# A change to a kernel

A Trainium2 kernel in Tile. Each change is traced through the code before it is run; then its result is given, and at the end why.

## The inputs

From the reference program:

~~~python
D_MODEL = 1024
BATCH = 1
SEQ = 256
DEPTH = 1
D_MIX = D_MODEL
D_CONV = D_MIX // 2
CONV_GROUPS = 8
D_GLA = D_MIX - D_CONV
GLA_HEADS = 4
HEAD_V = D_GLA // GLA_HEADS
HEAD_K = HEAD_V // 2
D_GLA_K = GLA_HEADS * HEAD_K
GATE_RANK = 16
GATE_NORMALIZER = 16.0
CHUNK = 64
D_FF = 2816
CONV_WIDTH = 3
EPS = 1e-6
SPLIT_SIZES = (D_CONV, D_CONV, D_CONV,
               D_GLA_K, D_GLA_K, D_GLA, D_GLA,
               GATE_RANK, GATE_RANK)
D_IN = sum(SPLIT_SIZES)
QBLK = 128
P_DIM = 256
MLA_HEADS = 8
Q_LORA = 256
KV_LORA = 128
NOPE_D = 64
ROPE_D = 32
V_D = 64
ROPE_THETA = 10000.0
ML_HEADS = 4
ML_HD = 128
ML_W = ML_HEADS * ML_HD
CONV_K = 4
MIX_W = MLA_HEADS * V_D + ML_W
IN_W = Q_LORA + KV_LORA + ROPE_D + ML_W + ML_W + ML_HEADS + ML_HEADS
N_GROUPS = 4
EXPERTS_PER_GROUP = 8
N_EXPERTS = N_GROUPS * EXPERTS_PER_GROUP
TOP_K = 2
D_EXPERT = 256
MOE_BLK = 128
_drawn_inputs = setup_inputs
def setup_inputs(seed=0):
    out = dict(first_inputs(seed))
    for name, value in second_inputs(seed + 1).items():
        if name != "x":
            out[name + "_2"] = value
    return out
def setup_inputs(seed=0):
    import zlib
    import numpy as np
    out = dict(_drawn_inputs(seed))
    spreads = {}
    factors = {'gate_bias_fwd': 2.871,
     'gate_bias_bwd': 2.804,
     'q_norm_g_2': 8.0,
     'kv_norm_g_2': 7.984,
     'conv_b_2': 3.882,
     'b_igate_2': 64.0,
     'mh_norm_g_2': 13.791,
     'ml_skip_2': 24.863,
     'b_router_group_2': 64.0,
     'b_router_expert_2': 42.057,
     'norm_ple_g_2': 64.0,
     'norm_ffn_g_2': 6.189}
    for name, (base, spread) in spreads.items():
        noise = np.random.default_rng([zlib.crc32(name.encode()), seed]).standard_normal(out[name].shape)
        drawn = base * np.exp(spread * noise) if base else spread * noise
        out[name] = jnp.asarray(drawn.astype(out[name].dtype))
    for name, factor in factors.items():
        out[name] = (out[name] * factor).astype(out[name].dtype)
    return out
~~~

## The kernel

This version passes the check below. Parts that the changes do not touch are left out, as marked.

~~~python
import itertools
import math
from contextlib import ExitStack
import numpy as np
import concourse.bass as bass
import concourse.tile as tile
from concourse import mybir
FT = mybir.dt.float32
FR = mybir.dt.float32r
BF = mybir.dt.bfloat16
I32 = mybir.dt.int32
U32 = mybir.dt.uint32
AF = mybir.ActivationFunctionType
OP = mybir.AluOpType
AX = mybir.AxisListType
PSUM = bass.MemoryType.PSUM
T = 256
D = 1024
KT = 8
FF = 22
EPS = 1e-6
QUADS = (4, 6, 8, 10, 12, 14)
BLOCKS = [(4, 6), (0, 1), (2, 3), (8, 10), (12, 14)]
UNITS = [g for b in BLOCKS for g in b]
SPARE = 6
AFTER = UNITS[UNITS.index(SPARE) + 1]
COLS = {}
def _col_layout():
    at = 0
# ... lines 30 to 36 stand in the diff
NCOL = _col_layout()
WARM = 10
class Act:
    SETS = {AF.Exp: "natural_log_exp_and_others", AF.Ln: "natural_log_exp_and_others", AF.Silu: "silu_and_others",
            AF.Tanh: "silu_and_others", AF.Sin: "silu_and_others"}
# ... lines 42 to 44 left out
        self.now, self.users, self.load, self.block = None, [], None, None
# ... lines 46 to 48 left out
    def table(self, name):
        b = self.tc.nc.cur_bb
        if b is not self.block:
# ... lines 52 to 57 left out
    def activation(self, out, in_, func, **kw):
        name = self.SETS.get(func)
        if name:
            self.table(name)
        i = self.eng.activation(out, in_, func, **kw)
        if name:
            if self.load is not None:
                self.order(i.ins, self.load)
            self.users.append(i.ins)
        return i
class Kern:
    def __init__(self, ctx, tc, I, out, dump=None):
        self.ctx, self.tc, self.I, self.out, self.dump = ctx, tc, I, out, dump
        self.keep = None
        self.nc = tc.nc
        self.V, self.A, self.PE, self.SP, self.G = self.nc.vector, Act(tc), self.nc.tensor, self.nc.sync, self.nc.gpsimd
    def col(self, name, i=0, rows=slice(None)):
        at, n = COLS[name]
        return self.cols[rows, at + i:at + i + 1]
    def split(self, hl, src, scale=None, eng=None):
        h, l = hl if isinstance(hl, tuple) else (hl[:, 0], hl[:, 1])
        if scale is None:
            a = self.A.activation(h, src, AF.Copy)
            v = (eng or self.V).tensor_tensor(l, src, h.bitcast(FT), op=OP.subtract)
        else:
            a = self.A.activation(h, src, AF.Copy, scale=scale)
            v = self.V.scalar_tensor_tensor(l, src, scale, h.bitcast(FT), op0=OP.mult, op1=OP.subtract)
# ... lines 85 to 87 left out
    def mm3(self, ps, wH, wL, xH, xL, first, last):
        self.mm(ps, wH, xH, first, False)
        self.mm(ps, wH, xL, False, False)
        self.mm(ps, wL, xH, False, last)
    def mm(self, ps, lhsT, rhs, first=True, last=True):
        return self.kept(self.PE.matmul(ps, lhsT, rhs, start=first, stop=last, skip_group_check=True))
    def warm(self, n, ps=None):
        ps = ps or self.bank()
# ... lines 96 to 98 left out
    def kept(self, i):
        if self.keep:
            if self.keep is not True:
                self.A.order(i.ins, self.keep.ins)
            self.keep = i
        return i
    def rsqrt(self, out, src):
        self.A.activation(out, src, AF.Ln, bias=self.epsc[:, 0:1])
        self.A.activation(out, out, AF.Exp, scale=-0.5)
    def acc(self, name="acc"):
        return self.pp.tile([128, 512], FT, name=name, tag="acc", bufs=4)
    def bank(self, name="mm"):
        return self.pp.tile([128, 512], FT, name=name, tag="mm", bufs=4)
# ... lines 112 to 132 left out
    def _prep(self, eng=None):
        u = self.n_prep
        pg, i = self.where[u]
        while pg not in self.raw_t:
# ... lines 137 to 153 left out
    def pump(self, after=(), most=4, eng=None, ahead=3):
# ... lines 155 to 161 left out
        bank = bank or self.bank
        ps = [bank(), bank()]
# ... lines 164 to 179 left out
    def rows_product(self, acc, hls, acts, first, last):
        for b in range(4):
            for i, (hl, a) in enumerate(zip(hls, acts)):
                for s in range(2):
                    ms = slice((2 * b + s) * 128, (2 * b + s + 1) * 128)
                    self.mm3(acc[b][:, s * T:(s + 1) * T], hl[:, 0, ms], hl[:, 1, ms], a[:, 0], a[:, 1],
                             first and i == 0 and s == 0, last and i == len(hls) - 1)
    def run(self):
        tc, ctx = self.tc, self.ctx
        self.const = ctx.enter_context(tc.tile_pool(name="const", bufs=1))
# ... lines 190 to 199 left out
        self.lp = ctx.enter_context(tc.tile_pool(name="long", bufs=1, reuse_waits="tile"))
        with tc.tile_pool(name="b1", bufs=1) as self.b1:
# ... lines 202 to 212 left out
    def consts(self):
        V, G, c = self.V, self.G, self.const
        jp = self.bm.tile([128, 128], I32, name="jp")
        G.iota(jp, pattern=[[1, 128]], base=0, channel_multiplier=-1)
        self.ident = c.tile([128, 128], FT, name="ident")
        V.tensor_scalar(self.ident, jp, 0, None, op0=OP.is_equal)
        self.ident1 = self.bm.tile([128, 128], FT, name="ident1")
        V.tensor_scalar(self.ident1, self.ident, 1.0, None, op0=OP.add)
        self.upper = self.bm.tile([128, 128], I32, name="upper")
# ... lines 222 to 230 stand in the diff
        I, b1, c, bm = self.I, self.b1, self.const, self.bm
        mm, mm3, col = self.mm, self.mm3, self.col
        self.cols = c.tile([128, NCOL], FT, name="cols")
        xT = self.xT = c.tile([128, KT, T], FT, name="xT", tag="c8")
        self.onb = c.tile([128, 128], BF, name="onb")
# ... lines 236 to 242 left out
        A.dma_start(self.cols, I["cols"])
        self._load()
        SP.dma_start(*self.first_page[0])
        SP.dma_start(lr_raw, I["w_lr"])
        SP.dma_start(*self.first_page[1])
        for j in range(1, 4):
            if j == 2:
                SP.dma_start(*self.first_page[2])
# ... lines 251 to 257 stand in the diff
        G.memset(self.epsc[:, 1:2], 1.0)
        xHL = self.two("xHL", [128, KT, T])
        sq = b1.tile([128, KT, T], FT, name="sq", tag="w8", bufs=3)
        lrw = bm.tile([128, 2, KT, 32], FR, name="lrw")
        self.split(lrw, lr_raw)
        for kt in range(KT):
            self.split((xHL[0][:, kt], xHL[1][:, kt]), xT[:, kt], col("g_mix", kt))
# ... lines 265 to 277 left out
        rb_b2 = rb[:, None, :].to_broadcast([128, 2, T])
        rb2_b2 = rb2[:, None, :].to_broadcast([128, 2, T])
# ... lines 280 to 293 left out
        V.scalar_tensor_tensor(q, pq, 0.125, rb_b2, op0=OP.mult, op1=OP.mult)
        V.tensor_tensor(k, pk, rb_b2, op=OP.mult)
        V.tensor_tensor(rb2, rb, rb, op=OP.mult)
# ... lines 297 to 305 left out
        for s in range(4):
            src = ppre[s // 2][:, (s % 2) * T:(s % 2 + 1) * T]
            A.activation(e[:, s], src, AF.Abs, bias=col("gate_bias", s))
            V.tensor_scalar(mn[:, s], src, col("gate_bias", s), 0.0, op0=OP.add, op1=OP.min)
        A.activation(e, e, AF.Exp, scale=-1.0)
        A.activation(e, e, AF.Ln, bias=self.epsc[:, 1:2])
# ... lines 312 to 324 left out
        A.activation(en, cmf, AF.Exp, scale=-1.0 / 16)
        A.activation(ep, cmf, AF.Exp, scale=1.0 / 16)
        A.activation(fac, fac, AF.Exp, scale=1.0 / 16)
# ... lines 328 to 349 left out
        for g, pg in enumerate(self.strips()):
            V.tensor_tensor(sgo[:, 2 * g:2 * g + 2], pg, rb_b2, op=OP.mult)
        ps = [[self.acc() for r in range(2)] for d in range(2)]
        at = bm.tile([128, 2, 2, 2, 128], FT, name="at")
# ... lines 354 to 360 left out
        pt = self.bank()
# ... lines 362 to 403 left out
        V.tensor_tensor(gcr, pc, rb2_b2, op=OP.mult)
        V.tensor_tensor(u0, pv_, gcr, op=OP.mult)
# ... lines 406 to 432 left out
        V.tensor_tensor(gcr, pc, rb2_b2, op=OP.mult)
        pv_, pb = self.strips()
        V.tensor_tensor(u1, pv_, gcr, op=OP.mult)
# ... lines 436 to 438 left out
        acc = [self.acc() for _ in range(4)]
# ... lines 440 to 452 left out
    def boundary(self, acc, xT, g_post, g_next, xHL, fill):
        V, A, b1, mm, col = self.V, self.A, self.b1, self.mm, self.col
        sq = b1.tile([128, KT, T], FT, name="sqy", tag="w8", bufs=3)
        y = b1.tile([128, KT, T], FT, name="yg", tag="w8", bufs=3)
        ps = self.bank()
# ... lines 458 to 472 left out
        before = {}
        def seq(eng, i):
            if eng in before:
                A.order(i.ins, before[eng].ins)
            before[eng] = i
# ... lines 478 to 517 left out
        ps = self.bank()
        before = self.last_mm
        self.A.order(self.mm(ps[:, 0:T], self.onesD, self.sq[:, 0]).ins, before.ins)
        self.rsqrt(out, ps[:, 0:T])
    def feed_forward(self):
        V, A, b1, col, tc = self.V, self.A, self.b1, self.col, self.tc
# ... lines 524 to 528 left out
        acc = [self.acc() for _ in range(4)]
        NG = FF // 2
        aHL = {}
        for n in range(NG + 1):
            for m in {NG - 2: (NG - 2, NG - 1), NG - 1: (), NG: ()}.get(n, (n,)):
                pg = self.strips()
# ... lines 535 to 578 left out
    def consts2(self, ff, done):
        V, A, G, SP, c, b2c, I, col = self.V, self.A, self.G, self.SP, self.const, self.b2c, self.I, self.col
        def memset(out, value):
            A.order(G.memset(out, value).ins, self.folded.ins)
        self.w_m = b2c.tile([128, 3, 4, 128], FT, name="w_m")
        SP.dma_start(self.w_m, I["w_m"])
        self.wr = c.tile([128, KT, 36], FT, name="wr")
# ... lines 586 to 588 left out
        at = COLS["g_moe"][0]
# ... lines 590 to 598 left out
        V.tensor_scalar(ang[r], ang[r], col("rope", 0, r), None, op0=OP.mult)
        V.tensor_scalar(kk[r], ang[r], 1.0 / (2 * math.pi), col("rope", 1, r), op0=OP.mult, op1=OP.add)
        V.tensor_scalar(kk[r], kk[r], 12582912.0, None, op0=OP.add)
# ... lines 602 to 604 left out
        V.tensor_scalar(ang[r], ang[r], col("rope", 2, r), 3.1415925, op0=OP.add, op1=OP.min)
        V.tensor_scalar(ang[r], ang[r], -3.1415925, None, op0=OP.max)
        A.activation(cs[r], ang[r], AF.Sin)
        V.tensor_scalar(cs[r], cs[r], col("rope", 3, r), None, op0=OP.mult)
        tri = self.tri = b2c.tile([128, 384], FT, name="tri")
        memset(tri, 0.0)
        for a0 in (0, 256):
            G.affine_select(out=tri[:, a0:a0 + 128], in_=tri[:, a0:a0 + 128], pattern=[[1, 128]], base=0,
                            channel_multiplier=-1, compare_op=OP.is_ge, fill=1e30)
# ... lines 614 to 631 left out
    def ple(self, n, pHL):
        hl = self.take().rearrange("p a (k n) -> p a k n", k=2)
        ns = slice(n * 512, (n + 1) * 512)
# ... lines 635 to 642 left out
    def block2(self):
        tc = self.tc
        V, A, G, PE, SP = self.V, self.A, self.G, self.PE, self.SP
        mm, mm3, col = self.mm, self.mm3, self.col
        lp = self.lp
        ring = self.ctx.enter_context(tc.tile_pool(name="ring0", bufs=1, reuse_waits="tile"))
        self.first = {j: ring.tile([128, 2048], FT, name="pg", tag=f"pg{j}") for j in (15, 16)}
# ... lines 650 to 662 left out
        first_pt = [b2.tile([128, 384], FT, name="pt", tag="pt", bufs=3)]
# ... lines 664 to 672 left out
        V.tensor_tensor(fz[g], pmi[g, 0], r3[g], op=OP.mult)
# ... lines 674 to 676 left out
        A.activation(fe[g], fz[g], AF.Abs, bias=col("gate_if", 1, g))
        A.activation(fe[g], fe[g], AF.Exp, scale=-1.0)
        A.activation(fe[g], fe[g], AF.Ln, bias=self.epsc[g, 1:2])
# ... lines 680 to 694 left out
            V.tensor_scalar(fz[g], fz[g], col("gate_if", 1, g), 0.0, op0=OP.add, op1=OP.min)
            V.tensor_tensor_scan(out=bb[g], data0=fz[g], data1=fe[g], initial=0.0, op0=OP.add, op1=OP.subtract)
            V.scalar_tensor_tensor(rows[g, 0], iz[g], col("gate_if", 0, g), bb[g], op0=OP.add, op1=OP.subtract)
# ... lines 698 to 709 left out
        for b, ps in enumerate(self.strips(lambda kt: compressed() if kt == 4 else None, bank=self.acc)):
# ... lines 711 to 719 left out
        for b, ps in enumerate(pz):
            V.tensor_tensor(sz[:, 2 * b:2 * b + 2], ps, r3b, op=OP.mult)
        hl = self.take()
        for h in range(4):
            ps = self.bank()
            for s in range(2):
                ws = slice((2 * h + s) * 64, (2 * h + s + 1) * 64)
# ... lines 727 to 770 left out
        def attend(hp, p0, p1):
            po = self.acc()
            for s in range(2):
# ... lines 774 to 778 left out
                pt = first_pt.pop() if first_pt else b2.tile([128, 384], FT, name="pt", tag="pt", bufs=3)
# ... lines 780 to 784 left out
                hs = slice(h * 64, (h + 1) * 64)
# ... lines 786 to 892 left out
        ring = self.ctx.enter_context(tc.tile_pool(name="ring", bufs=1, reuse_waits="tile"))
        self.first.update({j: ring.tile([128, 2048], FT, name="pg", tag=f"pg{j}") for j in range(13)})
        self.rings.update({j: ring for j in range(13)})
        self.load_pages(self.slots.index("raw", 3))
        acc = [[self.acc() for n in range(2)] for t in range(2)]
# ... lines 898 to 902 left out
        def part(t, n, kts, c0=0, c1=512):
            ts, ns = slice(t * 128, (t + 1) * 128), slice(n * 512 + c0, n * 512 + c1)
# ... lines 905 to 934 left out
        seq = self.seq
# ... lines 936 to 957 left out
    def seq(self, e, i, n=None):
        for j in [i] if n is None else itertools.islice(i, n):
            if e in self.seqs:
                self.A.order(j.ins, self.seqs[e].ins)
            self.seqs[e] = j
    def x3_init(self, ps):
        self.x3_ps = ps
        self.x3 = self.const.tile([128, 2, D], FT, name="x3", tag="c8")
        self.x3T = self.lp.tile([128, 2, KT, 128], FT, name="x3T", tag="hlB1")
        self.ss = self.lp.tile([128, 5], FT, name="ss")
        self.r4 = self.lp.tile([128, 2], FT, name="r4")
# ... lines 969 to 975 left out
    def x3_squares(self, t, n, junk):
        return self.A.activation(junk[:, 4 * n:4 * n + 4].rearrange("p k m -> p (k m)"), self.x3_ps[t][n], AF.Square,
                                 accum_out=self.ss[:, 2 * t + n:2 * t + n + 1])
# ... lines 979 to 986 left out
    def x3_columns(self, t, n, k0=0, k1=4, pt=None):
        pt = pt or self.bank()
# ... lines 989 to 998 left out
    slots = ["hlB0", 15, 16, 0, "raw", 3, 1, 2, 4, 5, 6, 12, 11, 9, 7, 8, 10, "raw", "raw", "hlA0", "hlA1", 13, "hlB1"]
    NS = len(slots)
    def page_init(self):
        self.n_page, self.last_page = 0, None
        self.order, self.done, self.tiles = [], set(), {}
# ... lines 1004 to 1006 left out
        for g in UNITS:
            up = [k for j in range(4) for k in self.places(g, j)]
            self.todo += down + up if g == AFTER else up + down
# ... lines 1010 to 1013 left out
    def places(g, j):
        return [(g, j), (g + 1, j)] if g in QUADS else [(g, j)]
    def page(self, src, dt=FT):
        j = self.slots[self.n_page % self.NS]
# ... lines 1018 to 1022 left out
        else:
            t = self.first.pop(j, None) or self.rings[j].tile([128, 2048], dt, name="pg", tag=f"pg{j}")
        if src is not None:
            i = self.SP.dma_start(t if len(src.shape) == 2 else t.rearrange("p (e n) -> p e n", e=2), src)
            if self.last_page is not None:
# ... lines 1028 to 1030 left out
    def load_pages(self, n=None):
        if n is None:
            n = self.NS + next((i for i, k in enumerate(self.order) if k not in self.done), len(self.order))
        while self.todo and self.n_page < n:
            g, j = k = self.todo.pop(0)
# ... lines 1036 to 1042 left out
        V = self.V
        yi = pool.tile([128, n], I32, name="rs_i", tag="rs_i", bufs=2)
        t = pool.tile([128, n], FT, name="rs_t", tag="rs_t", bufs=2)
        V.tensor_scalar(yi, x.bitcast(I32), 1, None, op0=OP.logical_shift_right)
# ... lines 1047 to 1053 left out
    def moe(self):
        tc, lp = self.tc, self.lp
        V, A, G, PE, I = self.V, self.A, self.G, self.PE, self.I
        mm, col, seq = self.mm, self.col, self.seq
        ctx = self.ctx
        self.rings[13] = ctx.enter_context(tc.tile_pool(name="ring2", bufs=1, reuse_waits="tile"))
        self.first[13] = self.rings[13].tile([128, 2048], FT, name="pg", tag="pg13")
        mp = self.mp = ctx.enter_context(tc.tile_pool(name="moe", bufs=1, side="right", reuse_waits="tile"))
        pages, load_pages = self.epages, self.load_pages
# ... lines 1063 to 1069 stand in the diff
        ics = [places(0, 512 * UNITS[0])]
        ie = mp.tile([1, 32], BF, name="ie")
        G.iota(ie, pattern=[[256, 32]], base=0, channel_multiplier=0, allow_small_or_imprecise_dtypes=True)
        ig = mp.tile([128, 8], FT, name="ig")
        G.iota(ig, pattern=[[1024, 8]], base=0, channel_multiplier=0, allow_small_or_imprecise_dtypes=True)
        upb, onb = self.upb, self.onb
        x3, r4 = self.x3, self.r4
# ... lines 1077 to 1083 stand in the diff
            yield V.scalar_tensor_tensor(gh[:, t], ic, c1, gh[:, t], op0=OP.is_equal, op1=OP.add)
        prk = self.logits[1]
        def ranks(t):
            at = prk[:, 64 + 32 * t:96 + 32 * t]
            mm(at, onb[0:1], ie, True, False)
# ... lines 1089 to 1092 left out
        def codes(t):
            for n in range(2):
                yield V.scalar_tensor_tensor(jo[:, t, n], self.routed[t][0][:, n], 1.0, prk[:, 64 + 32 * t:96 + 32 * t],
                                             op0=OP.mult, op1=OP.mult, accum_out=cw[:, n, t:t + 1])
            yield from one_hot(ics[0], gh0, t, cw[:, 0, t:t + 1], cw[:, 1, t:t + 1])
        ghs, xgs = {0: gh0}, {}
        gps = {}
        def gather_mm(b, k2, t):
            gh = ghs[b]
            ps = gps.get((b, k2)) or gps.setdefault((b, k2), self.bank())
            for k in range(2):
                kt = 2 * k2 + k
                mm(ps[:, k * T:(k + 1) * T], x3[:, t, kt * 128:(kt + 1) * 128], gh[:, t], t + k == 0, t == 1)
        def gather(b, k2, pin=lambda e, i: None):
            if b not in xgs:
                xgs[b] = [mp.tile([128, KT, 128], FT, name="xg", tag="xg", bufs=2) for _ in range(2)]
            xg = xgs[b]
# ... lines 1110 to 1112 left out
            ps = gps.pop((b, k2))
            for k in range(2):
                kt = 2 * k2 + k
                pin(A, A.activation(xg[0][:, kt], ps[:, k * T:k * T + 128], AF.Copy, scale=col("g_moe", kt)))
            for k in range(2):
# ... lines 1118 to 1123 stand in the diff
            seq(V, steps, 1)
            seq(V, one, 1)
        gps[0, 0] = self.warm(7)
        for k2 in range(2):
            gather_mm(0, k2, 0)
# ... lines 1129 to 1136 left out
        counts = mp.tile([1, 34], I32, name="counts")
        most = rt[0][:, 0:2]
        seq(V, V.tensor_copy(counts[:, 0:32], pmx[0:1]))
        seq(V, V.tensor_reduce(most[:, 0:1], pmx, axis=AX.X, op=OP.max))
        seq(V, V.tensor_reduce(most[:, 1:2], pmx[:, 2 * QUADS[0]:2 * QUADS[0] + 4 * len(QUADS)], axis=AX.X, op=OP.max))
        pu = self.bank()
        gather(0, 0, seq)
        gather(0, 1, seq)
        gather(0, 2)
        for t in range(2):
            seq(A, A.activation(rt[t][:, 4:8], rt[t][:, 4:8], AF.Exp, accum_out=rt[t][:, 8:9]))
            seq(A, A.activation(rt[t][:, 3:4], rt[t][:, 3:4], AF.Exp))
# ... lines 1149 to 1182 stand in the diff
                return [(slice(32 * i, 32 * i + 32), g + i // 2, i % 2) for i in range(4)]
            return [(slice(64 * e, 64 * e + 64), g, e) for e in range(2)]
        def up(g, ps=None, kts=range(KT)):
            at = UNITS.index(g)
            xg = xgs[at // 2][at % 2]
            ps = ps or self.bank()
            for kt in kts:
                for es, pg, e in experts(g):
                    mm(ps[es], xg[:, kt, es], pages[pg, kt // 2][:, e, kt % 2], kt == 0, kt == KT - 1)
# ... lines 1192 to 1201 stand in the diff
            for f in range(2):
                self.kept(PE.transpose(ps[:, f * 128:(f + 1) * 128], a[:, f * 128:(f + 1) * 128], self.ident))
            at = mp.tile([128, 2, 128], FT, name="eat", tag="eat")
# ... lines 1205 to 1211 stand in the diff
                if g == UNITS[-1]:
                    self.warm(6, ps)
                ns = slice(n * 512, (n + 1) * 512)
                for f in range(2):
# ... lines 1216 to 1230 stand in the diff
        up(UNITS[0], pu, range(4))
        self.keep = None
        gather(0, 3)
# ... lines 1234 to 1275 stand in the diff
            self.keep = None
# ... lines 1277 to 1287 stand in the diff
        scatter(UNITS[-1])
        self.tail(acc, wpg)
    def route(self, t, scr):
        V, pw = self.V, self.pw
        lg, gl, eq, lm, other, rt, s = (scr[:, a:b] for a, b in ((0, 32), (32, 36), (36, 68), (68, 100), (164, 168),
# ... lines 1293 to 1295 left out
        yield V.scalar_tensor_tensor(scr[:, 0:36], self.logits[t][:, 0:36], self.r4[:, t:t + 1], self.br, op0=OP.mult,
                                     op1=OP.add)
        def first(out, x, m, compare):
            n = x.shape[-1]
            yield V.tensor_reduce(m, x, axis=AX.X, op=OP.max)
            yield V.scalar_tensor_tensor(eq[:, 0:n], x, m, pw[:, 0:n], op0=OP.is_equal, op1=OP.mult, accum_out=s)
            yield V.tensor_scalar(out, eq[:, 0:n], 2.0, s, op0=OP.mult, op1=compare)
        yield from first(other, gl, rt[:, 0:1], OP.is_le)
        yield V.scalar_tensor_tensor(lm.rearrange("p (g e) -> p g e", g=4), other[:, :, None].to_broadcast([128, 4, 8]),
                                     -1e30, lg.rearrange("p (g e) -> p g e", g=4), op0=OP.mult, op1=OP.add)
        yield from first(oh[:, 0], lm, rt[:, 1:2], OP.is_gt)
        yield V.scalar_tensor_tensor(lm, oh[:, 0], -3e30, lm, op0=OP.mult, op1=OP.add)
        yield from first(oh[:, 1], lm, rt[:, 2:3], OP.is_gt)
# ... lines 1309 to 1331 stand in the diff
                for j in range(6):
                    G.dma_start(pg[j // 2][:, (j % 2) * 1024:(j % 2 + 1) * 1024],
# ... lines 1334 to 1341 stand in the diff
                    ps = self.bank()
                    ks = slice(kt * 128, (kt + 1) * 128)
                    for t in range(2):
                        mm(ps[:, 0:NS], self.x3[:, t, ks], gh[:, t], t == 0, t == 1)
                    V.tensor_scalar(xg[:, kt], ps[:, 0:NS], col("g_moe", kt), None, op0=OP.mult)
                for q in range(chunks):
                    ps = self.bank()
                    for kt in range(KT):
# ... lines 1350 to 1369 stand in the diff
                    at = mp.tile([128, 2, n], FT, name="eato", tag="eat")
                    V.tensor_copy(at, pt[:, 0:2 * n].rearrange("p (f s) -> p f s", f=2))
                    y = mp.tile([128, D], FT, name="yo", tag="y")
                    w = pg[2].rearrange("p (h f c) -> p h f c", h=2, f=2)
                    for h in range(2):
                        hs = slice(h * 512, (h + 1) * 512)
# ... lines 1376 to 1382 stand in the diff
            V.tensor_scalar(ids, ids, 256.0, None, op0=OP.add)
    def tail(self, acc, wpg):
        lp, mp = self.lp, self.mp
        V, A, PE, SP, I = self.V, self.A, self.PE, self.SP, self.I
        gf = mp.tile([128, D], FT, name="gf", tag="xg", bufs=2)
        SP.dma_start(gf, self.bcast_rows(I["g_final"], D))
        last = dict(zip("AV", self.last))
        def seq(e, i):
            A.order(i.ins, last[e].ins)
            last[e] = i
            return i
        def split(hl, src, scale=None):
            for e, i in zip("AV", self.split(hl, src, scale)):
                seq(e, i)
        hls = [self.page(None, FR).rearrange("p (a n) -> p a n", a=2) for _ in range(KT)]
        def weight(kt):
            split(hls[kt], wpg[kt // 2][:, (kt % 2) * 1024:(kt % 2 + 1) * 1024], self.col("g_ple", kt))
        x4 = self.page(None).rearrange("p (t n) -> p t n", t=2)
        if self.dump == "x4":
            for t in range(2):
                for n in range(2):
                    V.tensor_copy(x4[:, t, n * 512:(n + 1) * 512], acc[t][n])
            SP.dma_start(self.out, x4)
# ... lines 1406 to 1412 stand in the diff
            ps = self.bank()
            for k in range(4):
                kt = 4 * n + k
                PE.transpose(ps[:, k * 128:(k + 1) * 128], x4[:, t, kt * 128:(kt + 1) * 128], self.ident)
            split(xHL[t][:, :, half[n]], ps)
        def product(ps, t, ns, kt):
            ks = slice(kt * 128, (kt + 1) * 128)
            self.mm3(ps, xHL[t][:, 0, ks], xHL[t][:, 1, ks], hls[kt][:, 0, ns], hls[kt][:, 1, ns], kt == 0, kt == KT - 1)
        seq("V", V.tensor_copy(x4[:, 0, half[0]], acc[0][0]))
        weight(0)
        seq("A", A.activation(x4[:, 0, half[1]], acc[0][1], AF.Copy))
# ... lines 1424 to 1426 left out
        def squares(t):
            for n in range(2):
                seq("A", A.activation(tmp[:, n], x4[:, t, half[n]], AF.Square, accum_out=ss[:, 2 * t + n:2 * t + n + 1]))
        for kt in range(KT):
            if kt == 4:
                seq("V", V.tensor_copy(x4[:, 1, half[0]], acc[1][0]))
                seq("A", A.activation(x4[:, 1, half[1]], acc[1][1], AF.Copy))
# ... lines 1434 to 1443 left out
        for t in range(2):
# ... lines 1445 to 1447 left out
            self.rsqrt_col(mp, r5[:, t:t + 1], s1, 1)
        out = self.page(None).rearrange("p (t n) -> p t n", t=2)
        s6 = mp.tile([128, 4], FT, name="s6")
        r6 = mp.tile([128, 2], FT, name="r6")
        turn = iter((0, 1) * 3)
        def piece(ps, t, ns):
            th = tmp[:, next(turn), 0:ns.stop - ns.start]
            seq("A", A.activation(th, ps, AF.Tanh, scale=r5[:, t:t + 1]))
            seq("V", V.scalar_tensor_tensor(th, th, 1.0, self.pl[:, t, ns], op0=OP.add, op1=OP.mult))
            seq("V", V.tensor_tensor(x4[:, t, ns], x4[:, t, ns], th, op=OP.add))
            return th
        def gain(eng, t, ns):
            eng.tensor_tensor(x4[:, t, ns], x4[:, t, ns], gf[:, ns], op=OP.mult)
        for n in range(2):
            th = piece(ps0[n], 0, half[n])
            A.activation(th, x4[:, 0, half[n]], AF.Square, accum_out=s6[:, n:n + 1])
        V.tensor_tensor(s6[:, 0:1], s6[:, 0:1], s6[:, 1:2], op=OP.add)
        V.tensor_scalar(s6[:, 0:1], s6[:, 0:1], 1.0 / D, EPS, op0=OP.mult, op1=OP.add)
        self.rsqrt_col(mp, r6[:, 0:1], s6[:, 0:1], 1)
        for n in range(2):
            gain(self.G, 0, half[n])
        cuts = [slice(0, 512), slice(512, 768), slice(768, 1024)]
        for i, ns in enumerate(cuts):
            ps = self.bank()[:, 0:ns.stop - ns.start]
# ... lines 1472 to 1476 left out
            else:
                seq("V", V.scalar_tensor_tensor(th, x4[:, 1, ns], 1.0, x4[:, 1, ns], op0=OP.mult, op1=OP.mult,
                                                accum_out=s6[:, 1 + i:2 + i]))
            if i < 2:
                gain(self.G, 1, ns)
# ... lines 1482 to 1487 left out
        A.activation(r6[:, 1:2], s6[:, 3:4], AF.Ln, bias=s6[:, 1:2], scale=1.0 / D)
        A.activation(r6[:, 1:2], r6[:, 1:2], AF.Exp, scale=-0.5)
        gain(V, 1, cuts[2])
        A.activation(out[:, 1, half[0]], x4[:, 1, half[0]], AF.Copy, scale=r6[:, 1:2])
# ... lines 1492 to 1494 left out
def _strip(w, cols):
    k = w.shape[0] // 128
    return w[:, cols].reshape(k, 128, -1).transpose(1, 0, 2)
def _unit(a):
    return np.ascontiguousarray(a).reshape(128, 1024)
def _pages(units):
    assert len(units) % 2 == 0
    u = np.stack(units).reshape(len(units) // 2, 2, 128, 1024).transpose(0, 2, 1, 3)
    return np.ascontiguousarray(u).reshape(len(units) // 2, 128, 2048)
def layout(x):
    f = np.float32
    g = {k: np.asarray(v) for k, v in x.items()}
    A = {}
    A["xT"] = np.ascontiguousarray(g["x"][0].T.reshape(8, 128, T).transpose(1, 0, 2))
    cols = np.zeros((128, NCOL), f)
    def put(name, a):
        at, n = COLS[name]
        a = np.asarray(a, f)
        cols[:a.shape[1], at:at + n] = a.reshape(n, -1).T
# ... lines 1514 to 1518 left out
    put("gate_bias", np.concatenate([g["gate_bias_fwd"].reshape(2, 128), g["gate_bias_bwd"].reshape(2, 128)]))
# ... lines 1520 to 1528 left out
    put("g_moe", g["norm_ffn_g_2"].reshape(8, 128))
    put("g_ple", g["norm_ple_g_2"].reshape(8, 128))
    at = COLS["gate_if"][0]
    cols[32:36, at] = g["b_igate_2"][0]
    cols[32:36, at + 1] = g["b_fgate_2"][0]
    at = COLS["rope"][0]
    inv = (f(1) / np.power(f(10000.0), np.arange(0, 32, 2, dtype=f) / f(32))).astype(f)
    cols[64:128, at] = np.tile(inv, 4)
    cols[64:96, at + 1] = 0.25
    cols[64:96, at + 2] = math.pi / 2
# ... lines 1539 to 1550 stand in the diff
    A["w_lr"] = np.ascontiguousarray(_strip(w_in, ar(3072, 3104)))
    up = np.zeros((32, 512), f)
    up[0:16, 0:256] = g["gate_up_fwd"][0]
    up[16:32, 256:512] = g["gate_up_bwd"][0]
    A["gate_up"] = up
    units = []
    def four(w, starts):
        c4 = _strip(w, np.concatenate([ar(at, at + 128) for at in starts]))
# ... lines 1559 to 1580 left out
    A["pos"] = np.ascontiguousarray(g["positions_2"][0])
    w = g["w_in_2"][0]
    sw = np.concatenate([ar(16, 32), ar(0, 16)])
    misc = np.zeros((1024, 128), f)
# ... lines 1585 to 1589 left out
    four(np.concatenate([misc, w[:, 256:384], w[:, 0:256]], 1), (0, 128, 256, 384))
# ... lines 1591 to 1593 left out
    units.append(_unit(np.concatenate([w[:, :, :64].reshape(128, 512), w[:, :, 64:].reshape(128, 512)], 1)))
    w = g["w_uq_2"][0].reshape(2, 128, 8, 96).transpose(1, 2, 0, 3)
    w = np.concatenate([w, w[..., 64 + sw]], -1)
    for h in range(2):
        units.append(_unit(w[:, 4 * h:4 * h + 4]))
    units.append(np.zeros((128, 1024), f))
# ... lines 1600 to 1602 left out
    A["w_m"] = np.ascontiguousarray(np.stack([g["w_mq_2"][0], g["w_mk_2"][0], g["w_mv_2"][0]]).transpose(2, 0, 1, 3))
    A["pT"] = np.ascontiguousarray(g["p_2"][0, 0].T.reshape(2, 128, T).transpose(1, 0, 2))
    wr = np.concatenate([g["w_router_expert_2"][0], g["w_router_group_2"][0]], 1)
    A["w_r"] = np.ascontiguousarray(_strip(wr, ar(36)))
    A["b_r"] = np.concatenate([g["b_router_expert_2"][0], g["b_router_group_2"][0]])
    gu = np.concatenate([g["w_gate_e_2"][0], g["w_up_e_2"][0]], -1).reshape(32, 4, 2, 128, 512).transpose(0, 1, 3, 2, 4)
# ... lines 1609 to 1628 left out
~~~

## The check

Each version is built for the chip and then run in the instruction-level simulator with its race detector on. The run must end, and the outputs must be finite and agree with the reference within bounds. A version can fail by a data race, a semaphore race, a deadlock, NaN or inf, wrong values, a read of memory that it has not written, or a refusal by the build. The simulator fills memory that was never written with NaN and refuses most reads of bytes that still belong to an earlier tile. Tile gives a tile its slot at its first write; tiles of one tag take their slots in the order in which the code first writes them, while other ready work may be reordered; a deadlock over slots is found when the kernel is built.

## Change 1, to the kernel above

~~~diff
--- before.py
+++ after.py
@@ -30,7 +30,7 @@
     for name, n in (("g_mix", 8), ("g_mix_post", 8), ("g_ffn", 8), ("g_ffn_post", 8), ("conv_a", 12),
                     ("gate_bias", 4), ("head_norm", 1), ("conv_ffn", 132), ("g_mix2", 8), ("g_q", 2),
                     ("g_kv", 1), ("conv_w", 16), ("conv_b", 4), ("mh_norm", 4), ("ml_skip", 4),
-                    ("g_moe", 8), ("g_ple", 8), ("gate_if", 2), ("rope", 4), ("slot", 16)):
+                    ("g_moe", 8), ("g_ple", 8), ("gate_if", 2), ("rope", 4)):
         COLS[name] = (at, n)
         at += n
     return at
@@ -222,9 +222,6 @@
         V.tensor_scalar(self.upper, jp, 0, None, op0=OP.is_gt)
         self.upb = c.tile([128, 128], BF, name="upb")
         V.tensor_scalar(self.upb, jp, 0, None, op0=OP.is_gt)
-        self.ones = c.tile([128, 128], FT, name="ones")
-        G.memset(self.ones, 1.0)
-        self.onesh = c.tile([128, 128], FT, name="onesh")
         G.memset(self.onesh, 1.0 / 128)
     def mixer(self, bm_cm):
         V, A, G, PE, SP = self.V, self.A, self.G, self.PE, self.SP
@@ -251,7 +248,8 @@
             SP.dma_start(xT[:, 2 * j:2 * j + 2], I["xT"][:, 2 * j:2 * j + 2])
         self._load()
         self._load()
-        self.onesD = c.tile([128, 128], FT, name="onesD")
+        ones = c.tile([128, 2, 128], FT, name="ones", tag="ones")
+        self.onesD, self.onesh = ones[:, 0], ones[:, 1]
         G.memset(self.onesD, 1.0 / D)
         self.epsc = c.tile([128, 2], FT, name="epsc")
         G.memset(self.epsc[:, 0:1], EPS)
@@ -1063,7 +1061,7 @@
         load_pages(self.NS - 2)
         def places(b, base=0):
             n = 32 if BLOCKS[b][0] in QUADS else 64
-            ic = mp.tile([128, T], FT, name="ic", tag="ic")
+            ic = self.const.tile([128, T], FT, name="ic", tag="ones")
             G.iota(ic.rearrange("p (e r) -> p e r", r=n), pattern=[[256, T // n], [1, n]], base=base, channel_multiplier=0,
                    allow_small_or_imprecise_dtypes=True)
             return ic
@@ -1077,7 +1075,7 @@
         scr = mp.tile([128, 308], FT, name="scr", tag="y")
         jo = scr[:, 0:128].rearrange("p (t n e) -> p t n e", t=2, n=2)
         pk = self.pk
-        cw = mp.tile([128, 5, 2], FT, name="cw")
+        cw = mp.tile([128, 4, 2], FT, name="cw")
         gh0 = mp.tile([128, 2, T], FT, name="gh", tag="gh")
         def one_hot(ic, gh, t, c0, c1):
             yield V.tensor_scalar(gh[:, t], ic, c0, None, op0=OP.is_equal)
@@ -1118,6 +1116,10 @@
                 kt = 2 * k2 + k
                 pin(V, V.tensor_scalar(xg[1][:, kt], ps[:, k * T + 128:(k + 1) * T], col("g_moe", kt), None, op0=OP.mult))
         self.keep = True
+        for t in range(2):
+            for n in range(2):
+                ns = slice(n * 512, n * 512 + 512)
+                seq(A, A.activation(x3[:, t, ns], x3[:, t, ns], AF.Copy, scale=r4[:, t:t + 1]))
         ranks(0)
         steps, one = self.route(1, scr[:, 128:308]), codes(0)
         for _ in range(4):
@@ -1149,34 +1151,35 @@
             seq(V, V.scalar_tensor_tensor(rt[t][:, 8:9], rt[t][:, 3:4], 1.0, rt[t][:, 8:9], op0=OP.add, op1=OP.mult))
             V.reciprocal(cw[:, 2, t:t + 1], rt[t][:, 8:9])
             V.tensor_tensor(cw[:, 3, t:t + 1], cw[:, 2, t:t + 1], rt[t][:, 3:4], op=OP.mult)
-        V.tensor_copy(cw[:, 4], r4)
         V.scalar_tensor_tensor(most[:, 1:2], most[:, 1:2], 32.0, most[:, 0:1], op0=OP.add, op1=OP.max)
         V.tensor_copy(counts[:, 32:34], most[0:1])
         cg = mp.tile([128, 2, 2, 8], FT, name="cg")
         load_pages(self.NS)
         acc = self.x3_ps
         gts = {}
+        def code(b, n, t):
+            at = BLOCKS[b][0] // 2
+            return cg[:, n, t, at:at + 1] if b else cw[:, n, t:t + 1]
         def gather_prep(b):
-            gh = mp.tile([128, 2, T], FT, name="gh", tag="gh")
+            ghs[b] = mp.tile([128, 2, T], FT, name="gh", tag="gh")
             if b == 1 or (BLOCKS[b][0] in QUADS) != (BLOCKS[b - 1][0] in QUADS):
                 ics.append(places(b))
-            at = BLOCKS[b][0] // 2
             for t in range(2):
-                list(one_hot(ics[-1], gh, t, cg[:, 0, t, at:at + 1], cg[:, 1, t, at:at + 1]))
-            ghs[b] = gh
-        def scatter_prep(g):
-            gt = mp.tile([128, T], FT, name="gt", tag="gt", bufs=2)
-            ws = mp.tile([128, 4], FT, name="wsl", tag="wsl", bufs=3)
-            pid = col("slot", g)
-            V.tensor_scalar(gt, rowb[:, 0], pid, None, op0=OP.is_equal)
-            V.scalar_tensor_tensor(gt, rowb[:, 1], pid, gt, op0=OP.is_equal, op1=OP.add)
-            jk = mp.tile([128, T], FT, name="jk", tag="ea")
-            for n in range(2):
-                V.scalar_tensor_tensor(jk, rowb[:, n], pid, rowb[:, 2 + n], op0=OP.is_equal, op1=OP.mult,
-                                       accum_out=ws[:, n:n + 1])
-            V.tensor_tensor(ws[:, 2:3], ws[:, 0:1], ws[:, 1:2], op=OP.add)
-            V.scalar_tensor_tensor(jk, gt, 1.0, rowb[:, 4], op0=OP.mult, op1=OP.mult, accum_out=ws[:, 3:4])
-            gts[g] = (gt, ws[:, 2:3], ws[:, 3:4])
+                list(one_hot(ics[-1], ghs[b], t, code(b, 0, t), code(b, 1, t)))
+        def weights(i):
+            w = mp.tile([128, 2, 2, 128], FT, name="w", tag="y")
+            ic = ics[-1][:, (i % 2) * 128:(i % 2 + 1) * 128]
+            for t in range(2):
+                for n in range(2):
+                    V.tensor_scalar(w[:, t, n], ic, code(i // 2, n, t), cw[:, 2 + n, t:t + 1], op0=OP.is_equal, op1=OP.mult)
+                V.tensor_tensor(w[:, t, 0], w[:, t, 0], w[:, t, 1], op=OP.add)
+            return w
+        def weights_t(i, w):
+            ps = self.bank()
+            for t in range(2):
+                self.kept(PE.transpose(ps[:, t * 128:(t + 1) * 128], w[:, t, 0], self.ident))
+            gts[UNITS[i]] = mp.tile([128, T], FT, name="gt", tag="gt", bufs=2)
+            A.activation(gts[UNITS[i]], ps[:, 0:T], AF.Copy)
         ys = {}
         def experts(g):
             if g in QUADS:
@@ -1192,10 +1195,10 @@
             if kts[-1] == KT - 1:
                 self.used(g, range(4))
             return ps
-        def glu(g, ps):
-            a = mp.tile([128, T], FT, name="ea", tag="ea")
-            A.activation(a, ps[:, 0:T], AF.Silu, scale=gts[g][2])
-            V.scalar_tensor_tensor(a, ps[:, T:2 * T], gts[g][2], a, op0=OP.mult, op1=OP.mult)
+        def glu(ps):
+            a = self.const.tile([128, T], FT, name="ea", tag="wr")
+            A.activation(a, ps[:, 0:T], AF.Silu)
+            V.tensor_tensor(a, ps[:, T:2 * T], a, op=OP.mult)
             return a
         def act_t(a):
             ps = self.bank()
@@ -1205,7 +1208,6 @@
             V.tensor_copy(at, ps[:, 0:T].rearrange("p (f s) -> p f s", f=2))
             return at
         def down(g, at):
-            ws = gts[g][1]
             y = mp.tile([128, D], FT, name="y", tag="y")
             for n in range(2):
                 ps = self.bank()
@@ -1216,15 +1218,15 @@
                     for es, pg, e in experts(g):
                         mm(ps[es], at[:, f, es], pages[pg, 4 + n][:, e, f], f == 0, f == 1)
                 if n:
-                    v = V.tensor_scalar(y[:, ns], ps, ws, None, op0=OP.mult)
+                    v = V.tensor_copy(y[:, ns], ps)
                 else:
-                    a = A.activation(y[:, ns], ps, AF.Copy, scale=ws)
+                    a = A.activation(y[:, ns], ps, AF.Copy)
             self.last = a, v
             ys[g] = y
             if g != SPARE:
                 self.used(g, (4, 5))
         def scatter(g):
-            gt, y = gts.pop(g)[0], ys.pop(g)
+            gt, y = gts.pop(g), ys.pop(g)
             for n in range(2):
                 for t in range(2):
                     mm(acc[t][n], gt[:, t * 128:(t + 1) * 128], y[:, n * 512:(n + 1) * 512], False, g == UNITS[-1])
@@ -1234,42 +1236,32 @@
         up(UNITS[0], pu, range(4, KT))
         V.tensor_tensor(cg, cw[:, 0:2, :, None].to_broadcast([128, 2, 2, 8]),
                         ig[:, None, None].to_broadcast([128, 2, 2, 8]), op=OP.subtract)
-        rowb = mp.tile([128, 5, T], FT, name="rowb", tag="rowb")
-        pr = [self.bank(), self.bank()]
-        for t in range(2):
-            dg = mp.tile([128, 5, 128], FT, name="dg", tag="y")
-            V.tensor_tensor(dg, self.ident[:, None].to_broadcast([128, 5, 128]),
-                            cw[:, :, t, None].to_broadcast([128, 5, 128]), op=OP.mult)
-            mm(pr[0], self.ones, dg[:, 0:4].rearrange("p n k -> p (n k)"))
-            A.activation(rowb[:, 0:4, t * 128:(t + 1) * 128], pr[0].rearrange("p (n k) -> p n k", n=4), AF.Copy)
-            if t == 0:
-                pr[0] = self.bank()
-            mm(pr[1][:, t * 128:(t + 1) * 128], self.ones, dg[:, 4])
-        A.activation(rowb[:, 4], pr[1][:, 0:T], AF.Copy)
-        scatter_prep(UNITS[0])
+        weights_t(0, weights(0))
         for i, g in enumerate(UNITS):
             prev, after = UNITS[i - 1] if i else None, UNITS[i + 1] if i + 1 < len(UNITS) else None
-            a = glu(g, pu)
+            a = glu(pu)
             b = i // 2 + 1 if i // 2 + 1 < len(BLOCKS) else None
-            if b and i % 2 == 0:
-                gather_prep(b)
             self.keep = True
             if b and i % 2:
                 gather(b, 2)
                 gather(b, 3)
             if after is None:
                 at = act_t(a)
-            if prev is not None and g not in (AFTER, UNITS[-2]):
+            if prev is not None and g != AFTER:
                 scatter(prev)
             if prev is not None and after is not None:
                 at = act_t(a)
-            if after is not None and g != SPARE:
+            then = after is not None and g != SPARE
+            if then:
+                w = weights(i + 1)
+            if b and i % 2 == 0:
+                gather_prep(b)
+            if then:
                 pu = up(after)
+                weights_t(i + 1, w)
             if b and i % 2 == 0:
                 gather(b, 0)
                 gather(b, 1)
-            if g == UNITS[-2]:
-                scatter(prev)
             if prev is None:
                 at = act_t(a)
             down(g, at)
@@ -1277,11 +1269,11 @@
             if g == SPARE:
                 scatter(g)
                 load_pages()
-                self.overflow(acc, cw, rowb, counts)
+                self.overflow(acc, cw, counts)
                 self.used(g, (4, 5))
+                w = weights(i + 1)
                 pu = up(after)
-            if after is not None:
-                scatter_prep(after)
+                weights_t(i + 1, w)
             load_pages()
         wpg = [self.page(I["wpg"][j]) for j in range(4)]
         self.pl = self.page(self.pl_dram).rearrange("p (t n) -> p t n", t=2)
@@ -1309,23 +1301,21 @@
         yield V.tensor_tensor(self.pk[:, t], oh[:, 0], oh[:, 1], op=OP.add)
         yield V.tensor_tensor(rt[:, 3:4], rt[:, 2:3], rt[:, 1:2], op=OP.subtract)
         yield V.tensor_scalar(rt[:, 4:8], gl, rt[:, 0:1], None, op0=OP.subtract)
-    def overflow(self, acc, cw, rowb, counts):
+    def overflow(self, acc, cw, counts):
         tc, nc = self.tc, self.nc
         most = nc.values_load(counts[:, 33:34], min_val=0, max_val=T + 32)
         with tc.If(most > 64):
-            self.more_places(2 * QUADS[0], 4 * len(QUADS), 32, 32, 1, acc, cw, rowb, counts)
+            self.more_places(2 * QUADS[0], 4 * len(QUADS), 32, 32, 1, acc, cw, counts)
             most = nc.values_load(counts[:, 32:33], min_val=0, max_val=T)
             with tc.If(most > 64):
-                self.more_places(0, 32, 64, 96, 2, acc, cw, rowb, counts)
-    def more_places(self, first, n_experts, rank, n, chunks, acc, cw, rowb, counts):
+                self.more_places(0, 32, 64, 96, 2, acc, cw, counts)
+    def more_places(self, first, n_experts, rank, n, chunks, acc, cw, counts):
         V, A, G, PE, SP, I, mp = self.V, self.A, self.G, self.PE, self.SP, self.I, self.mp
         mm, col = self.mm, self.col
         pg = [self.tiles[k] for j in (4, 5) for k in self.places(SPARE, j)]
         NS = n * chunks
-        ids = self.const.tile([128, NS + chunks], FT, name="ids", tag="wr")
-        base = first * 256 + rank
-        G.iota(ids[:, 0:NS], pattern=[[1, NS]], base=base, channel_multiplier=0, allow_small_or_imprecise_dtypes=True)
-        G.iota(ids[:, NS:], pattern=[[n, chunks]], base=base, channel_multiplier=1, allow_small_or_imprecise_dtypes=True)
+        ids = pg[3][:, 1536:1536 + NS]
+        G.iota(ids, pattern=[[1, NS]], base=first * 256 + rank, channel_multiplier=0, allow_small_or_imprecise_dtypes=True)
         with self.tc.For_i(first, first + n_experts, 1) as e:
             count = self.nc.values_load(counts[:, bass.ds(e, 1)], min_val=0, max_val=T)
             with self.tc.If(count > rank):
@@ -1334,8 +1324,8 @@
                                 I["we"][bass.ds(e * 6 + j, 1)].rearrange("o p n -> p (o n)"))
                 gh = mp.tile([128, 2, NS], FT, name="gho", tag="gh")
                 for t in range(2):
-                    V.tensor_scalar(gh[:, t], ids[:, 0:NS], cw[:, 0, t:t + 1], None, op0=OP.is_equal)
-                    V.scalar_tensor_tensor(gh[:, t], ids[:, 0:NS], cw[:, 1, t:t + 1], gh[:, t],
+                    V.tensor_scalar(gh[:, t], ids, cw[:, 0, t:t + 1], None, op0=OP.is_equal)
+                    V.scalar_tensor_tensor(gh[:, t], ids, cw[:, 1, t:t + 1], gh[:, t],
                                            op0=OP.is_equal, op1=OP.add)
                 xg = pg[3][:, 0:KT * NS].rearrange("p (k s) -> p k s", k=KT)
                 for kt in range(KT):
@@ -1350,20 +1340,18 @@
                         w = pg[kt // 4].rearrange("p (k n) -> p k n", k=4)
                         mm(ps[0:n], xg[:, kt, q * n:(q + 1) * n], w[:, kt % 4], kt == 0, kt == KT - 1)
                     gt = mp.tile([128, T], FT, name="gto", tag="gt", bufs=2)
-                    jk = mp.tile([128, T], FT, name="jko", tag="ea")
-                    ws = mp.tile([128, 4], FT, name="wso", tag="wsl", bufs=3)
-                    pid = ids[0:n, NS + q:NS + q + 1]
-                    V.tensor_scalar(gt[0:n], rowb[0:n, 0], pid, None, op0=OP.is_equal)
-                    V.scalar_tensor_tensor(gt[0:n], rowb[0:n, 1], pid, gt[0:n], op0=OP.is_equal, op1=OP.add)
-                    for i in range(2):
-                        V.scalar_tensor_tensor(jk[0:n], rowb[0:n, i], pid, rowb[0:n, 2 + i], op0=OP.is_equal, op1=OP.mult,
-                                               accum_out=ws[0:n, i:i + 1])
-                    V.tensor_tensor(ws[0:n, 2:3], ws[0:n, 0:1], ws[0:n, 1:2], op=OP.add)
-                    V.scalar_tensor_tensor(jk[0:n], gt[0:n], 1.0, rowb[0:n, 4], op0=OP.mult, op1=OP.mult,
-                                           accum_out=ws[0:n, 3:4])
-                    a = mp.tile([128, T], FT, name="eao", tag="ea")
-                    A.activation(a[0:n], ps[0:n, 0:T], AF.Silu, scale=ws[0:n, 3:4])
-                    V.scalar_tensor_tensor(a[0:n], ps[0:n, T:2 * T], ws[0:n, 3:4], a[0:n], op0=OP.mult, op1=OP.mult)
+                    for t in range(2):
+                        w = mp.tile([128, 2, n], FT, name="wo", tag="y")
+                        for i in range(2):
+                            V.tensor_scalar(w[:, i], ids[:, q * n:(q + 1) * n], cw[:, i, t:t + 1], cw[:, 2 + i, t:t + 1],
+                                            op0=OP.is_equal, op1=OP.mult)
+                        V.tensor_tensor(w[:, 0], w[:, 0], w[:, 1], op=OP.add)
+                        pt = self.bank()
+                        PE.transpose(pt[0:n, 0:128], w[:, 0], self.ident)
+                        V.tensor_copy(gt[0:n, t * 128:(t + 1) * 128], pt[0:n, 0:128])
+                    a = self.const.tile([128, T], FT, name="eao", tag="wr")
+                    A.activation(a[0:n], ps[0:n, 0:T], AF.Silu)
+                    V.tensor_tensor(a[0:n], ps[0:n, T:2 * T], a[0:n], op=OP.mult)
                     pt = self.bank()
                     for f in range(2):
                         PE.transpose(pt[:, f * n:(f + 1) * n], a[0:n, f * 128:(f + 1) * 128], self.ident[0:n, 0:n])
@@ -1376,7 +1364,7 @@
                         ps = self.bank()
                         for f in range(2):
                             mm(ps[0:n], at[:, f], w[:, h, f], f == 0, f == 1)
-                        V.tensor_scalar(y[0:n, hs], ps[0:n], ws[0:n, 2:3], None, op0=OP.mult)
+                        V.tensor_copy(y[0:n, hs], ps[0:n])
                     for t in range(2):
                         for h in range(2):
                             mm(acc[t][h], gt[0:n, t * 128:(t + 1) * 128], y[0:n, h * 512:(h + 1) * 512], False, False)
@@ -1406,7 +1394,7 @@
             return
         xHL = [self.page(None, FR).rearrange("p (a n) -> p a n", a=2) for _ in range(2)]
         ss = mp.tile([128, 4], FT, name="ss5")
-        tmp = mp.tile([128, 2, 512], FT, name="tmp", tag="rowb")
+        tmp = mp.tile([128, 2, 512], FT, name="tmp", tag="xg", bufs=2)
         r5 = mp.tile([128, 2], FT, name="r5")
         half = [slice(0, 512), slice(512, 1024)]
         def transposed(t, n):
@@ -1539,12 +1527,6 @@
     cols[64:96, at + 3] = 1.0
     cols[96:112, at + 3] = -1.0
     cols[112:128, at + 3] = 1.0
-    at = COLS["slot"][0]
-    p = np.arange(128)
-    for n in range(16):
-        cols[:, at + n] = (2 * n + p // 64) * 256 + p % 64
-    for n in QUADS:
-        cols[:, at + n] = (2 * n + p // 32) * 256 + p % 32
     A["cols"] = cols
     w_in = g["w_in"][0]
     ar = np.arange
~~~

### Trace

1. The hunks, in order.
- COLS: `slot` (16 columns) leaves the column table, so `NCOL` shrinks by 16.
- `consts`: the tile `self.ones`, its memset and the allocation of `self.onesh` are removed. `G.memset(self.onesh, 1.0 / 128)` stays.
- `mixer`: one tile `ones` [128, 2, 128], tag `ones`, pool `const`, now defines `self.onesD` and `self.onesh`.
- `places`: `ic` moves from pool `mp` to pool `const`, tag `ones`.
- `cw` shrinks from 5 rows to 4.
- Four ScalarE copies scale `x3` in place by `r4`.
- `cw[:, 4]` and `scatter_prep` go; `code`, `weights` (tag `y`) and `weights_t` (tag `mm` bank, tag `gt`) come.
- `glu` drops its scale, and `a` moves to pool `const`, tag `wr`.
- `down` and `scatter` drop the weight column.
- The `rowb` block goes and the unit loop is reordered.
- `overflow` and `more_places` drop `rowb`; `ids` becomes `pg[3][:, 1536:1536 + NS]`; `gto` is built by transposes.
- `tail`: `tmp` moves to tag `xg`, bufs 2.
- `layout`: the `slot` columns are no longer filled.

2. Is `self.onesh` defined before its first use? After the change `consts` ends with `V.tensor_scalar(self.upb, jp, 0, None, op0=OP.is_gt)` and `G.memset(self.onesh, 1.0 / 128)`. The only printed assignment left is `self.onesD, self.onesh = ones[:, 0], ones[:, 1]` in `mixer`. `Kern.__init__` sets `ctx`, `tc`, `I`, `out`, `dump`, `keep`, `nc` and the engines, and nothing named `onesh`. The memset is legal only if `consts()` is called after that line of `mixer`.

3. Where is `consts()` called? The call is not printed; it stands in left-out lines, either those of `run` (190 to 199, 202 to 212) or those of `mixer` (236 to 242, 265 onward). The printed lines give this much:
- `consts` allocates from `self.bm`, and `mixer` begins with `bm = self.bm`, so that pool exists before both.
- The printed part of `mixer` up to line 264 uses none of `ident`, `ident1`, `upper`, `upb` or `onesh`.
- `mixer` makes its own `onb`, `onesD` and `epsc` next to the first loads, apart from `consts`. This split fits a program that makes the few early constants first and calls `consts` later.
- In the passing code `onesh` is memset in `consts` and `onesD` in `mixer`, which works in either order.
A call before line 252 raises an AttributeError while the kernel is traced. A call after it writes the second half of `ones`. The printed lines do not fix which holds.

4. Tag `ones`, one slot. `ones` takes 2 × 128 × 4 = 1024 bytes per partition and `ic` takes 256 × 4 = 1024, so the sizes agree. The first `ic` is written by `G.iota` at the top of `moe` and needs `ones` released. The one printed reader is `self.mm(ps[:, 0:T], self.onesD, self.sq[:, 0])` near line 520, well before `moe`. The printed `tail` forms its norms by `accum_out` and reads neither half. No printed line still uses `self.ones` or `col("slot", ...)`.

5. The life of `ic`. `UNITS` = 4, 6, 0, 1, 2, 3, 8, 10, 12, 14. New tiles come at b = 1 (n = 64) and b = 3 (n = 32), and b = 0 uses base 512 × 4 = 2048.
- Before the loop, `weights(0)` reads `ics[0][:, 0:128]` with `code(0, ...)` = `cw`, the absolute code, which matches base 2048.
- i = 0: `weights(1)` reads `ics[0][:, 128:256]`, then `gather_prep(1)` replaces the tile.
- i = 1 (g = SPARE): `then` is false; after `overflow`, `weights(2)` reads the n = 64 tile with `at` = 0.
- i = 4: `weights(5)` reads the n = 64 tile, then `gather_prep(3)` makes the n = 32 one.
- i = 5: `weights(6)` uses b = 3 and `at` = 4, so the code is less 4096 = 16 × 256, and expert 16 is the first of g = 8.
- i = 7, 8: `weights(8)` and `weights(9)` use `at` = 6 and the same n = 32 tile.
Each read precedes the next iota, because `weights` stands above `gather_prep`.

6. Tag `y`, one slot, is shared by `scr`, `w` and `y`. Does a `w` wait for a slot whose release stands later in the code?
- `weights(0)` follows the last use of `scr` in routing.
- i = 0: `w`, `weights_t`, then `down` writes `y`.
- i = 1: `scatter(4)` frees `y`, `down(6)`, `scatter(6)`, `overflow`, `weights(2)`, `weights_t`.
- i = 2 (g = AFTER = 0): no `y` is live, since `scatter(g)` ran at SPARE.
- i = 8: the condition is now `g != AFTER`, so `scatter(10)` precedes `weights(9)`.
- i = 9: `act_t`, `scatter(12)`, `down(14)`, final scatter.
Under `self.keep` the TensorE order is scatter, `act_t`, `up`, `weights_t`, gather, `down`. `w` depends on the scatter only, and `y` on the transposes only, so the chain has no cycle.

7. Tag `gt`, two slots. At trip i, `scatter(prev)` frees one slot before `weights_t(i + 1)` writes, leaving `gts[g]` and `gts[after]`. At SPARE both are freed before `gto`. Tag `mm` has four banks: `pu` is live across `weights_t`, whose bank is freed by `A.activation(gts[...], ps[:, 0:T], AF.Copy)`. `weights_t(0, ...)` takes one bank where `pr` took three.

8. The values. The router reads `self.logits[t]` times `r4`, apart from `x3`. The gathers now carry the `r4` scale through `x3`, which replaces the scale in `glu`. Does the residual suffer? `acc = self.x3_ps` is the PSUM copy, and the scaling touches only the SBUF tile. `x3T` is filled by `x3_columns`; its calls are left out, and Tile orders earlier reads before the in-place write. `gt` holds `cw[:, 2 + n]` at [slot, token], so the weight is applied once, in `scatter`.

9. Tag `wr`. `a` takes 1024 bytes and `wr` takes 8 × 36 × 4 = 1152. `ids` has left this tag, so `eao` finds the slot free after `act_t`. In `more_places`, `xg` spans 8 × 32 = 256 or 8 × 192 = 1536 columns, and `ids` spans 1536 to 1568 or 1536 to 1728 of 2048. SPARE is in QUADS, so `pg` has four pages, and the DMA writes `pg[0]` to `pg[2]` only. `w` is rebound to `wo` inside the chunk, and both weight views are assigned again before use. Each VectorE multiply has at most one PSUM input.

10. `tail`: `gf` and `tmp` hold the two `xg` slots, each 4096 bytes. Both earlier `xg` tiles are released by the last two `up` calls.

11. Weighing. Steps 4 to 10 close on printed lines. The open place is `G.memset(self.onesh, 1.0 / 128)`: the removed lines take out the allocation directly above it, and only a call of `consts()` after line 252 makes it valid. An earlier call would stop the build on every run, ahead of any other fault. The early constants kept in `mixer` favour the later call, without proving it. The riskiest new access shown is `w` in the single `y` slot, closed by `if prev is not None and g != AFTER: scatter(prev)` ahead of `weights(i + 1)`. The forecast is a pass, with a refusal at build as the main alternative.

Verdict before the run: it passes the check (chance of passing: 57 in 100).

### Result

The version passed the check.

## Why change 1 passed

A near version deadlocked:

~~~text
DeadlockException: Deadlock detected!
Tile ic_5654 (needed by I-5655, InstIota from kernel.py::1065) is waiting for a slot of tag 'ones' of pool 'const' (bufs=1); all of that tag's slots are held by ic_4924.
Tile gto_5216 (needed by I-5135, BassTileConditionalBlock from kernel.py::1305) is waiting for a slot of tag 'gt' of pool 'moe' (bufs=2); only 1 of that tag's slots is held (by gt_5094), but this control-flow block can't start until as many are free as its body uses.
Tile pb_5447 (needed by I-5448, InstDMACopy from kernel.py::1024) is waiting for a slot of tag 'hlA1' of pool 'long' (bufs=1); all of that tag's slots are held by pb_4756.
[cut]
~~~

From that version to this one:

~~~diff
--- before.py
+++ after.py
@@ -1252,11 +1252,11 @@
             if prev is not None and after is not None:
                 at = act_t(a)
-            if after is not None:
+            then = after is not None and g != SPARE
+            if then:
                 w = weights(i + 1)
             if b and i % 2 == 0:
                 gather_prep(b)
-            if after is not None and g != SPARE:
+            if then:
                 pu = up(after)
-            if after is not None:
                 weights_t(i + 1, w)
             if b and i % 2 == 0:
@@ -1272,5 +1272,7 @@
                 self.overflow(acc, cw, counts)
                 self.used(g, (4, 5))
+                w = weights(i + 1)
                 pu = up(after)
+                weights_t(i + 1, w)
             load_pages()
         wpg = [self.page(I["wpg"][j]) for j in range(4)]
~~~

The weak place is tag `gt` (bufs=2) at the SPARE trip, where `self.overflow(acc, cw, counts)` opens `tc.If(most > 64)`. The deciding rule comes from the message, here for tag `gt`: this control-flow block cannot start until as many of that tag's slots are free as its body uses. The body writes three `gto` tiles (`chunks` 1 and 2), so it uses both slots.

Here `then = after is not None and g != SPARE` is false at i = 1 (g = 6), so no new `gt` is written. `scatter(prev)` releases the tile of unit 4 and `scatter(g)` that of unit 6. Both slots are free at the block, and `weights_t(i + 1, w)` follows it.

The near version ran `weights_t(i + 1, w)` under `if after is not None:`, ahead of the block. `gt_5094` is likely the tile of unit 0. Its release is `scatter(prev)` at i = 3, behind the block, so `gto_5216` waits for ever. The waits of `ic_5654` and `pb_5447` are likely consequences: their slots are likely released only after the block.

The kernel before the change was protected in the same way, with `scatter_prep(after)` behind `overflow`. A run on the chip: not run.

The trace in hindsight. Step 7 held the deciding fact, "At SPARE both are freed before `gto`", without the block rule. Step 11 ranked the `y` slot riskiest instead.

False in step 6: "`w` depends on the scatter only, and `y` on the transposes only". At i = 0 and 2, `w` waits for the previous `w`'s transposes; at i = 1 and 9, `y` waits for `scatter(prev)`. The TensorE order given there is not general either: at i = 1, 3, 5 and 7 `gather(b, 2)` and `gather(b, 3)` stand ahead of the scatter, at i = 0 `act_t` follows the gathers, and at i = 9 it precedes the scatter.

False in step 7: "`scatter(prev)` frees one slot before `weights_t(i + 1)` writes". Trips 0 and 2 have no scatter; only one slot is held there.

Steps 3, 4, 6 and 8 rested on left-out lines, so "Steps 4 to 10 close on printed lines" in step 11 is false. The pass settles the `onesh` doubt of steps 2, 3 and 11: the name is defined before its memset.

To carry over. When a change moves the preparation of the next unit's tile in a loop that contains a `tc.If` block, count for each tag the slots held at the block's entry and the slots its body uses. A tile written before the block, not used in it and released only after it deadlocks when the body needs every slot of that tag.
